# A change to a kernel

A Trainium2 kernel in Tile. Each change is traced through the code before it is run; then its result is given, and at the end why.

## The inputs

From the reference program:

~~~python
D_MODEL = 1024
BATCH = 1
SEQ = 256
DEPTH = 2
N_META = 16
D_MIX = D_MODEL
ATTN_WIDTH = D_MIX // 2
CONV_CH = D_MIX - ATTN_WIDTH
N_ATTN_HEADS = 4
V_HEAD_DIM = ATTN_WIDTH // N_ATTN_HEADS
HEAD_DIM = V_HEAD_DIM // 2
QK_WIDTH = N_ATTN_HEADS * 2 * HEAD_DIM
IN_WIDTH = 2 * QK_WIDTH + ATTN_WIDTH + 2 * CONV_CH
CONV_WIDTH = 31
D_FF = -(-8 * D_MODEL // (3 * 256)) * 256
ROPE_THETA = 10000.0
Q_BLOCK = 128
NORM_EPS = 1e-5
DEPTH_2 = 1
GDN_HEADS = 8
GDN_DK = 128
GDN_DV = 128
GDN_CONV = 4
GDN_CHUNK = 64
DIL_PATTERN = ((128, 1), (512, 4), (2048, 16))
DIL_HEADS_PER_GROUP = 4
DIL_HD = 128
DIL_BLOCK = 128
N_EXPERTS = 64
TOP_K = 8
N_GROUPS = 8
TOPK_GROUPS = 4
D_EXPERT = 256
D_SHARED = 256
ROUTE_SCALE = 2.5
MOE_TOKEN_BLOCK = 512
EPS = 1e-6
GDN_QK_W = GDN_HEADS * GDN_DK
GDN_V_W = GDN_HEADS * GDN_DV
N_DIL_GROUPS = len(DIL_PATTERN)
DIL_HEADS = N_DIL_GROUPS * DIL_HEADS_PER_GROUP
DIL_W = DIL_HEADS * DIL_HD
DIL_OUT_W = DIL_HEADS_PER_GROUP * DIL_HD
def setup_inputs(seed=0):
    out = dict(first_inputs(seed))
    for name, value in second_inputs(seed + 1).items():
        if name != "x":
            out[name + "_2"] = value
    return out
def setup_inputs(seed=0):
    import zlib
    import numpy as np
    out = dict(_drawn_inputs(seed))
    spreads = {}
    factors = {'gdn_norm_g_2': 3.454, 'dil_q_norm_g_2': 6.506, 'dil_k_norm_g_2': 4.086}
    for name, (base, spread) in spreads.items():
        noise = np.random.default_rng([zlib.crc32(name.encode()), seed]).standard_normal(out[name].shape)
        drawn = base * np.exp(spread * noise) if base else spread * noise
        out[name] = __import__('jax').numpy.asarray(drawn.astype(out[name].dtype))
    for name, factor in factors.items():
        out[name] = (out[name] * factor).astype(out[name].dtype)
    return out
~~~

## The kernel

This version passes the check below. Parts that the changes do not touch are left out, as marked.

~~~python
import math
from contextlib import ExitStack
import numpy as np
import concourse.bass as bass
import concourse.tile as tile
from concourse import mybir
from concourse._compat import with_exitstack
F32 = mybir.dt.float32
F32R = mybir.dt.float32r
I32 = mybir.dt.int32
AF = mybir.ActivationFunctionType
OP = mybir.AluOpType
NM, S, D = 16, 256, 1024
T = NM + S
QT = ((0, 16), (16, 128), (144, 128))
KC = D // 128
# ... lines 17 to 26 left out
AHEAD = 5
PR0 = 9
ORDER = ("svacpnwwww", "svacpnwwww")
GQ, GK, GV, GZ, GB, DQ, DK, DV, GA, GBB = 0, 1024, 2048, 3072, 4096, 4112, 5648, 7184, 8720, 9744
BIG = 1e6
LEAD = 6
MANY = {128: 4, 64: 22, 32: 32}
RANK = {128: LEAD, 64: LEAD + MANY[128], 32: 64 - MANY[32]}
CAP = np.array([64] * LEAD + [c for c, n in MANY.items() for _ in range(n)])
# ... lines 36 to 41 stand in the diff
    a = np.arange(128)
    c0, c1, c2, c3 = {}, {}, {}, {}
    c0["ident"] = np.eye(128)
    c0["ones"] = np.ones((128, 128))
    c0["triu"] = (a[:, None] <= a[None, :])
    p = np.zeros((128, 128))
    for m in range(128):
        if m % 64 < 32:
# ... lines 50 to 70 left out
    c3["slot"] = np.tile(np.arange(128)[None, :] + 1 - BIG, (128, 1))
# ... lines 72 to 74 left out
    for n, v in (("keyc", key), ("row", e), ("cap", CAP)):
# ... lines 76 to 85 left out
def dap(src, off, dims):
    return bass.AP(tensor=src.tensor, offset=src.offset + off, ap=dims)
def body(tc, I, out, dbg=None, stages=("b1", "mix", "moe")):
    ctx = ExitStack()
    with ctx:
        K(ctx, tc, I, out, dbg or {}).run(stages)
class K:
    def __init__(s, ctx, tc, I, out, dbg):
        s.ctx, s.tc, s.nc, s.I, s.out, s.dbg = ctx, tc, tc.nc, I, out, dbg
        nc = tc.nc
        s.nraw, s.nhi, s.late = 3, 3, False
        s.V, s.A, s.PE, s.G, s.SP = nc.vector, nc.scalar, nc.tensor, nc.gpsimd, nc.sync
        s.cp = ctx.enter_context(tc.tile_pool(name="cp", bufs=1))
        s.wp = ctx.enter_context(tc.tile_pool(name="wp", bufs=1))
        s.hp = ctx.enter_context(tc.tile_pool(name="hp", bufs=1))
        s.bp_ = [ctx.enter_context(ExitStack()) for _ in range(2)]
        s.bp = [e.enter_context(tc.tile_pool(name="bp" + n, bufs=1, side=n, reuse_waits="tile"))
                for e, n in zip(s.bp_, ("left", "right"))]
        s.xp = {}
        s.pp_ = ctx.enter_context(ExitStack())
        s.pp = s.pp_.enter_context(tc.tile_pool(name="pp", bufs=1, space=bass.MemoryType.PSUM))
# ... lines 107 to 113 left out
    def mm(s):
        return s.pm() if s.late else s.pp.tile([128, 512], F32, name="mm", bufs=3)
    def ax(s):
        return s.pm() if s.late else s.pp.tile([128, 512], F32, name="ax", bufs=3)
    def dx(s):
        return s.pp.tile([128, 512], F32, name="dx", bufs=2)
    def consts(s, pool, i):
        arr, off = BLOBS[i]
        t = pool.tile([128, arr.shape[1]], F32, name=f"blob{i}")
        s.SP.dma_start(t, s.I[f"blob{i}"])
        return {k: t[:, o:o + n] for k, (o, n) in off.items()}
    def weights(s, src, r0, nk, c0, split=True, ld=None):
        with s.tc.high_priority(offset=PRI):
            ld = ld or src.ap[-2][0]
            raw = s.wp.tile([128, 8, 256], F32, name="raw", bufs=s.nraw)
            s.SP.dma_start(raw[:, :nk], dap(src, r0 * ld + c0, [[ld, 128], [128 * ld, nk], [1, 256]]))
            if not split:
                return raw
            hi = s.wp.tile([128, 8, 256], F32R, name="hi", bufs=s.nhi)
            lo = s.wp.tile([128, 8, 256], F32R, name="lo", bufs=s.nhi)
            h2 = (nk + 1) // 2
            for a, b in ((0, h2), (h2, nk)):
                s.A.copy(hi[:, a:b], raw[:, a:b])
                s.V.tensor_tensor(lo[:, a:b], raw[:, a:b], hi[:, a:b].bitcast(F32), op=OP.subtract)
            return hi, lo
    def mm3(s, ps, w, k, c, x, kx, t0, n, start, stop):
        a, b = w[0][:, k, c:c + 128], w[1][:, k, c:c + 128]
        xh, xl = x[0][:, kx, t0:t0 + n], x[1][:, kx, t0:t0 + n]
        s.PE.matmul(ps[:, :n], a, xh, start=start, stop=False)
        s.PE.matmul(ps[:, :n], a, xl, start=False, stop=False)
        s.PE.matmul(ps[:, :n], b, xh, start=False, stop=stop)
    def block2(s, wb, x, t0, n, bank=None):
        bank = bank or s.mm
        ps = [bank(), bank()]
        tot, i = sum(nk for _, nk, _ in wb), 0
        for w, nk, k0 in wb:
            for k in range(nk):
                for p, c in zip(ps, (0, 128)):
                    s.mm3(p, w, k, c, x, k0 + k, t0, n, i == 0, i == tot - 1)
                i += 1
        return ps
    def tok2(s, w, x):
        ps = [s.mm(), s.mm()]
        for k in range(KC):
            for i, p in enumerate(ps):
# ... lines 159 to 163 left out
        return ps
    def rsqrt(s, out, in_, eps, scale):
        s.A.activation(out, in_, AF.Sqrt, bias=eps[:out.shape[0]], scale=scale)
        s.V.reciprocal(out, out)
    def columns(s, pool, to, names, eng, **kw):
        n = sum(r for _, r in names)
        pv = pool.tile([128, 128], F32, name="pv_" + names[0][0], **kw)
        po, o = {}, 0
        for nme, r in names:
            eng.dma_start(pv[o:o + r, :], dap(s.I[nme], 0, [[128, r], [1, 128]]))
# ... lines 174 to 176 left out
        s.PE.transpose(t[:, :n], pv[:n], s.C["ident"][:n, :n])
# ... lines 178 to 180 left out
    def run(s, stages):
        s.moe_next = "moe" in stages
        tc, cp, V = s.tc, s.cp, s.V
        with tc.high_priority(offset=FIRST):
            s.C = s.consts(cp, 0)
        s.eps5 = cp.tile([128, 1], F32, name="eps5")
        V.memset(s.eps5, 1e-5)
        s.eps6 = cp.tile([128, 1], F32, name="eps6")
        V.memset(s.eps6, 1e-6)
        if "b1" in stages:
            with tc.tile_pool(name="ap1", bufs=1, side="right") as s.ap:
                s.first_block()
        elif "mix" in stages:
            s.h = s.hp.tile([128, KC, T], F32, name="h", bufs=2)
            s.SP.dma_start(s.h, s.I["h_in"])
        if "h" in s.dbg:
            s.SP.dma_start(s.dbg["h"], s.h[:, :, NM:])
        if "mix" in stages:
            with tc.tile_pool(name="ap2", bufs=1, side="right", reuse_waits="tile") as s.ap:
                s.mixer()
        elif "moe" in stages:
            s.mod = cp.tile([128, 6, KC], F32, name="mod")
            s.SP.dma_start(s.mod, s.I["mod_in"])
            s.gf = cp.tile([128, KC], F32, name="gf")
            s.SP.dma_start(s.gf, s.I["gf_in"])
            s.xm = s.hp.tile([128, KC, T], F32, name="xm", tag="h", bufs=2)[:, :, :S]
            s.SP.dma_start(s.xm, s.I["xm_in"])
            with tc.tile_pool(name="ap2", bufs=1, side="right", reuse_waits="tile") as s.ap:
# ... lines 209 to 212 left out
        if "moe" in stages:
# ... lines 214 to 217 left out
            s.pp = s.ctx.enter_context(tc.tile_pool(name="pq", bufs=1, space=bass.MemoryType.PSUM, reuse_waits="tile"))
            s.ap = s.ctx.enter_context(tc.tile_pool(name="ap3", bufs=1, side="right", reuse_waits="tile"))
            s.moe()
    def norm_in(s, h, g, t0, n):
        ap, A, V = s.ap, s.A, s.V
# ... lines 223 to 235 left out
        with s.tc.high_priority(offset=200):
            s.rsqrt(r[:, sl], ss[:, :n], s.eps5, 1.0 / D)
        return (xh, xl), r
    def first_params(s):
        I, V, A, PE, ap, ident = s.I, s.V, s.A, s.PE, s.ap, s.C["ident"]
        cwr = ap.tile([124, 2, 128], F32, name="cwr", tag="sq", bufs=3)
        for l in range(2):
            s.G.dma_start(cwr[:, l, :], dap(I["conv_w"], l * CW * 512, [[128, 124], [1, 128]]))
        cw = ap.tile([128, 2, 124], F32, name="cw")
        t = s.ax()
        for l in range(2):
            PE.transpose(t[:, l * 124:(l + 1) * 124], cwr[:, l, :], ident[:124, :124])
        V.tensor_scalar(cw.rearrange("p a b -> p (a b)"), t[:, :248], 0.5, None, op0=OP.mult)
        lamv = ap.tile([128, 4, 2, 64], F32, name="lamv", tag="vf", bufs=2)
        for i, nme in enumerate(("lam_q1", "lam_k1", "lam_q2", "lam_k2")):
            s.G.dma_start(lamv[:, i], dap(I[nme], 0, [[0, 128], [64, 2], [1, 64]]))
# ... lines 252 to 263 left out
    def first_block(s):
        nc, I, V, A, PE, SP, ap, cp = s.nc, s.I, s.V, s.A, s.PE, s.SP, s.ap, s.cp
        C, ident = dict(s.C), s.C["ident"]
        xin = s.big(0, F32, (2, D))
        xm = s.big(1, F32, (D,))[:NM]
        with s.tc.high_priority(offset=FIRST):
            for o in range(0, D, D // 2):
                SP.dma_start(xin[:, :, o:o + D // 2], dap(I["x"], o, [[D, 128], [128 * D, 2], [1, D // 2]]))
            SP.dma_start(xm, I["meta_tokens"])
            P = s.columns(ap, ap, (("norm1_g", 16), ("b_glu", 16)), SP, tag="scr", bufs=3)
        h = s.hp.tile([128, KC, T], F32, name="h", bufs=2)
        for k in range(KC):
            p = s.ax()
            ks = slice(k * 128, (k + 1) * 128)
            PE.transpose(p[:, 0:NM], xm[:, ks], ident[:NM, :NM])
            for i in range(2):
                PE.transpose(p[:, NM + i * 128:NM + (i + 1) * 128], xin[:, i, ks], ident)
            V.tensor_copy(h[:, k], p[:, :T])
        s.scr, s.row = dict(tag="scr", bufs=3), dict(tag="qraw", bufs=2)
        s.nsq = dict(tag="sq", bufs=3)
        for l in range(2):
# ... lines 285 to 299 left out
            acc = sub(s1, nz, 4)
# ... lines 301 to 320 left out
            for i, (t0, n) in enumerate(((tq, nq), (0, T))):
# ... lines 322 to 324 left out
                for b in range(2):
                    w = s.weights(w_in, 0, 8, 512 * i + 256 * b)
                    for j, p in enumerate(s.block2([(w, 8, 0)], x, t0, n)):
                        raw = ap.tile([128, T], F32, name="qraw", bufs=2)
# ... lines 329 to 379 left out
                at = [s.ap.tile([128, KC * T], F32, name="at", tag=t) for t in ("xl", "xh")]
# ... lines 381 to 498 left out
            ps = [(s.mm, s.mm, s.mm, s.dx, s.dx, s.ax)[j]() for j in range(AHEAD)]
# ... lines 500 to 530 left out
            for b in range(4):
                ws = [(s.weights(I["w_down"][l], k0 * 128, nk, 256 * b), nk, k0) for k0, nk in ((0, 8), (8, 8), (16, 6))]
# ... lines 533 to 539 left out
    def ada(s):
        I, V, A, ap = s.I, s.V, s.A, s.ap
# ... lines 542 to 547 left out
        s.mod = s.cp.tile([128, 6, KC], F32, name="mod")
        s.nada = 0
    def ada_parts(s, n, ws=()):
        V, A, PE, ap = s.V, s.A, s.PE, s.ap
        mod = s.mod.rearrange("p a b -> p (a b)")
        for i in range(s.nada, s.nada + n):
# ... lines 554 to 559 left out
            row = ap.tile([128, 256], F32, name="adarow", **s.row)
# ... lines 561 to 565 left out
    def ada_ahead(s, n):
        ws = []
        for i in range(s.nada, s.nada + n):
            w = s.ap.tile([128, KC, 256], F32, name="wada", tag=("xh", "xl")[len(ws) % 2])
            src = s.I["w_ada_2"][0]
# ... lines 571 to 574 left out
    def mix_begin(s):
        P, V, cp = s.P2, s.V, s.cp
# ... lines 577 to 581 left out
        A, PE, hs = s.A, s.PE, slice(NM, T)
# ... lines 583 to 587 left out
    def mixer(s):
        nc, I, V, A, PE, SP, ap, cp = s.nc, s.I, s.V, s.A, s.PE, s.SP, s.ap, s.cp
        s.C2 = s.consts(ap, 2)
        C, C2, ident = s.C, s.C2, s.C["ident"]
# ... lines 592 to 599 left out
        P, mod, h = s.P2, s.mod, s.h
# ... lines 601 to 609 left out
        with s.tc.high_priority(offset=PRI):
# ... lines 611 to 617 left out
        xh = ap.tile([128, KC, S], F32R, name="hh")
        xl = ap.tile([128, KC, S], F32R, name="hl")
        x = (xh, xl)
        for k in range(KC):
# ... lines 622 to 624 left out
            last = V.scalar_tensor_tensor(xl[:, k], t, mod[:, 0, k:k + 1], xh[:, k].bitcast(F32), op0=OP.add, op1=OP.subtract)
# ... lines 626 to 652 left out
        V.tensor_tensor(yb[1], ybf, yb[0].bitcast(F32), op=OP.subtract)
# ... lines 654 to 666 left out
        for b in range(4):
            sg = []
# ... lines 669 to 702 left out
    def gdn_scalars(s, x, w_in):
        I, V, A, PE, ap = s.I, s.V, s.A, s.PE, s.ap
        raw = ap.tile([128, KC, 16], F32, name="wba", tag="scr", bufs=3)
        hi = ap.tile([128, KC, 16], F32R, name="wbah", tag="scr", bufs=3)
# ... lines 707 to 710 left out
        V.tensor_tensor(lo, raw, hi.bitcast(F32), op=OP.subtract)
# ... lines 712 to 728 left out
        V.tensor_scalar(beta, beta, 1.0, None, op0=OP.add)
# ... lines 730 to 733 left out
        V.tensor_scalar(g, g, 0.0, None, op0=OP.max)
        V.tensor_scalar(u, e, 1.0, None, op0=OP.add)
        V.scalar_tensor_tensor(e, u, -1.0, e, op0=OP.add, op1=OP.subtract)
        V.tensor_tensor(g, g, e, op=OP.subtract)
        A.activation(u, u, AF.Ln)
        V.tensor_tensor(g, g, u, op=OP.add)
# ... lines 740 to 751 left out
    def gdn_in(s, x, w_in, grp):
        V, A, PE, ap, C = s.V, s.A, s.PE, s.ap, s.C
# ... lines 754 to 760 left out
        for kind, c0 in enumerate((GK, GV, GQ)):
            for b in range(HG // 2):
                w = s.weights(w_in, 0, 8, c0 + 128 * h0 + 256 * b)
                for j, p in enumerate(s.block2([(w, 8, 0)], x, 0, S)):
                    hd = 2 * b + j
                    ct = (c0 // 128) + h0 + hd
                    acc = ap.tile([128, S], F32, name="cacc", tag="sc", bufs=6)
# ... lines 768 to 782 left out
    def gdn(s, pre, grp, ypre):
        V, A, PE, ap = s.V, s.A, s.PE, s.ap
        C, C2, ident = s.C, s.C2, s.C["ident"]
# ... lines 786 to 796 left out
        for c in range(2):
# ... lines 798 to 800 left out
            for hd in range(HG):
                PE.transpose(p[:, 128 * hd:128 * hd + 128], kf[:, hd, cs], ident)
# ... lines 803 to 806 left out
        for c in range(2):
# ... lines 808 to 810 left out
            V.tensor_tensor(kn[:, c], p3, rk[:, c, :, None].to_broadcast([128, HG, 128]), op=OP.mult)
            V.tensor_tensor(kb[:, c], kn[:, c], per(gs["beta"], c), op=OP.mult)
            p = s.ax()
            for hd in range(HG):
                PE.transpose(p[:, 128 * hd:128 * hd + 128], vf[:, hd, cs], ident)
            V.tensor_tensor(vb[:, c], p.rearrange("p (a b) -> p a b", b=128), per(gs["beta"], c), op=OP.mult)
            p = s.ax()
            for hd in range(HG):
                PE.transpose(p[:, 128 * hd:128 * hd + 128], kb[:, c, hd], ident)
            A.copy(qkb[:, :, c, 1, :], p.rearrange("p (a b) -> p a b", b=128))
# ... lines 821 to 825 left out
        for c in range(2):
            dt = ap.tile([128, HG, 128], F32, name="DT", tag="wT")
            p = s.ax()
            for hd in range(HG):
                PE.matmul(p[:, 128 * hd:128 * hd + 128], gs["g"][:, c, h0 + hd:h0 + hd + 1].to_broadcast([128, 128]),
# ... lines 831 to 835 left out
            for hd in range(HG):
                p = s.ax()
                PE.matmul(p[:, :256], kf[:, hd, 128 * c:128 * c + 128], qkb[:, hd, c], start=True, stop=True)
                V.scalar_tensor_tensor(AQ[:, 2 * hd + c], p[:, :256].rearrange("p (a b) -> p a b", a=2),
                                       rk[:, c, hd:hd + 1], dt[:, hd:hd + 1, :].to_broadcast([128, 2, 128]),
# ... lines 841 to 846 left out
        for lev in (1, 2, 4, 8, 16):
# ... lines 848 to 854 left out
            V.tensor_tensor(U, v3(p), C2[f"lev{lev}"][:, None, :].to_broadcast([128, NU, 32]), op=OP.mult)
            if lev == 1:
                V.tensor_tensor(X, eye[:, None, :].to_broadcast([128, NU, 32]), U, op=OP.subtract)
# ... lines 858 to 866 left out
        G = s.G
        G.memset(inv, 0.0)
        Y, X64 = inv[:, :, :128], inv[:64, :, 128:]
        for q in range(4):
            r = slice(32 * q, 32 * q + 32)
            A.copy(Y[r, :, r], Yp[r])
# ... lines 873 to 875 left out
        for b in range(2):
# ... lines 877 to 885 left out
            if b == 0:
                for u in range(NU):
                    PE.matmul(pu[ri, 32 * u:32 * u + 32], Yp[ri, u], U[ri, u], start=True, stop=True)
                A.copy(X64[0:32, :, 0:32], X[0:32])
                A.copy(X64[32:64, :, 32:64], X[32:64])
# ... lines 891 to 897 left out
        A.copy(U2[hi_], v3(p, 64)[hi_])
# ... lines 899 to 909 left out
        A.copy(u1, b3(p))
# ... lines 911 to 914 left out
        A.copy(st, b3(p))
# ... lines 916 to 919 left out
        A.copy(o[:, 0], b3(p))
# ... lines 921 to 924 left out
        A.activation(wT, b3(p), AF.Copy, scale=-1.0)
# ... lines 926 to 930 left out
        for hd in range(HG):
# ... lines 932 to 934 left out
            A.copy(vn[:, hd], p[:, :128])
# ... lines 936 to 947 left out
        V.tensor_tensor(so, so, rq, op=OP.mult)
        for c in range(2):
            V.tensor_tensor(o[:, c], o[:, c], so[:, c, :, None].to_broadcast([128, HG, 128]), op=OP.mult)
            p = s.ax()
            for hd in range(HG):
                PE.transpose(p[:, 128 * hd:128 * hd + 128], o[:, c, hd], ident)
            A.activation(ypre[:, hsl, 128 * c:128 * c + 128], b3(p), AF.Copy, scale=s.P2["gdn_norm_g_2"])
    def dilated(s, x, w_in, pair, yb):
        nc, I, V, A, PE, ap = s.nc, s.I, s.V, s.A, s.PE, s.ap
        C2, ident = s.C2, s.C["ident"]
# ... lines 958 to 960 left out
        for kind, (c0, dst) in enumerate(((DK, kf), (DQ, qf), (DV, None))):
            for g in range(3):
                w = s.weights(w_in, 0, 8, c0 + 512 * g + 256 * pair)
                for i, p in enumerate(s.tok2(w, x)):
                    if kind == 2:
                        A.copy(vt[:, g, i], p[:, :256])
# ... lines 967 to 974 left out
                    V.tensor_tensor(tk, p3, ss[:, :, None].to_broadcast([128, 2, 128]), op=OP.mult)
                    pt = s.dx()
                    for j in range(2):
                        PE.transpose(pt[:, 128 * j:128 * j + 128], tk[:, j], ident)
# ... lines 979 to 981 left out
        for j in range(2):
            for i in range(2):
# ... lines 984 to 986 left out
                ps = [s.dx() for _ in range(i + 1)]
                for g in range(3):
                    o = g * nk
                    PE.matmul(ps[o // 512][:, o % 512:o % 512 + nk], qf[:, g, j, 128 * i:128 * i + 128],
                              kf[:, g, j, :nk], start=True, stop=True)
                mk = C2["dil"]
                if i:
                    V.tensor_tensor_reduce(pr[:, :512], ps[0], mk[:, :512], 1.0, -3e38, OP.add, OP.max, st[:, 0:1])
                    V.tensor_tensor_reduce(pr[:, 512:], ps[1][:, :256], mk[:, 512:], 1.0, st[:, 0:1], OP.add, OP.max,
                                           st[:, 1:2])
                else:
                    V.tensor_tensor_reduce(pr[:, :384].rearrange("p (a b) -> p a b", a=3),
                                           ps[0][:, :384].rearrange("p (a b) -> p a b", a=3),
# ... lines 1000 to 1002 left out
                A.activation(pr[:, :3 * nk], pr[:, :3 * nk], AF.Exp, bias=st[:, 2:3], accum_out=st[:, 3:4])
                V.reciprocal(st[:, 3:4], st[:, 3:4])
                pT = ap.tile([128, 768], F32, name="dpT", tag="dpT", bufs=1)
                for o in range(0, 3 * nk, 512):
                    n = min(512, 3 * nk - o)
                    p = s.dx()
                    for b in range(0, n, 128):
                        PE.transpose(p[:, b:b + 128], pr[:, o + b:o + b + 128], ident)
                    A.copy(pT[:, o:o + n], p[:, :n])
# ... lines 1012 to 1018 left out
        for i in range(2):
            p = s.dx()
            for j in range(2):
                PE.transpose(p[:, 128 * j:128 * j + 128], yt[:, i, j], ident)
            A.copy(yb[:, 2 * pair:2 * pair + 2, 128 * i:128 * i + 128], p[:, :256].rearrange("p (a b) -> p a b", a=2))
    def score_begin(s):
        ap, PE = s.ap, s.PE
        s.C3 = s.consts(s.cp, 3)
        s.wr = [ap.tile([128, 4, 64], F32, name="wr", tag="sc", bufs=6) for _ in range(2)]
        for i, w in enumerate(s.wr):
            s.SP.dma_start(w, dap(s.I["w_router_2"], 512 * 64 * i, [[64, 128], [128 * 64, 4], [1, 64]]))
        s.rb = s.cp.tile([128, 64], F32, name="rb")
        s.SP.dma_start(s.rb, dap(s.I["router_bias_2"], 0, [[0, 128], [1, 64]]))
        p = s.ax()
        for k in range(KC):
            PE.matmul(p[:, :64], s.mod[:, 3, k:k + 1].to_broadcast([128, 128]), s.wr[k // 4][:, k % 4],
                      start=(k == 0), stop=(k == KC - 1))
# ... lines 1036 to 1042 stand in the diff
        sq = ap.tile([128, S], F32, name="msq", tag="sc", bufs=6)
        A.activation(sq, xm[:, k], AF.Square)
        for i, p in enumerate(s.sst):
            PE.matmul(p[:, 0:1], sq[:, 128 * i:128 * i + 128], s.C["ones"][:, 0:1], start=(k == 0), stop=(k == KC - 1))
        xg = s.xg[:, k]
        A.activation(xg, xm[:, k], AF.Copy, scale=s.gf[:, k:k + 1])
        for i, p in enumerate(s.lg):
            PE.matmul(p[:, :64], xg[:, 128 * i:128 * i + 128], s.wr[k // 4][:, k % 4], start=(k == 0),
# ... lines 1051 to 1057 stand in the diff
        s.sc = s.cp.tile([128, 2, 64], F32, name="scores")
        for i in range(2):
            last = V.scalar_tensor_tensor(s.sc[:, i], s.lg[i][:, :64], rt[:, i:i + 1], s.br, op0=OP.mult, op1=OP.add)
        s.scored = A.activation(s.sc, s.sc, AF.Sigmoid)
        s.h2t = s.hp.tile([128, KC, T], F32, name="h2t", tag="h", bufs=2)
        s.h2t = s.h2t.rearrange("p a b -> p (a b)")[:, :2 * D].rearrange("p (a b) -> p a b", a=2)
        for b, bank in ((0, s.mm), (1, s.ax)):
            for i in range(2):
                p = bank() if i or not b else s.mm()
                for j in range(4):
                    PE.transpose(p[:, 128 * j:128 * j + 128], s.xg[:, 4 * b + j, 128 * i:128 * i + 128], s.C["ident"])
                js = slice(512 * b, 512 * b + 512)
                with s.tc.issue_after(last.ins):
                    V.scalar_tensor_tensor(s.h2t[:, i, js], p, rt[:, i:i + 1], s.b2[:, js], op0=OP.mult, op1=OP.add)
        with s.tc.issue_after(s.scored.ins):
            A.activation(s.cp.tile([128, 1], F32, name="early"), s.eps6, AF.Silu)
    def pm(s):
        return s.pp.tile([128, 512], F32, name="pm", bufs=4)
    def accbank(s, i):
        return s.pp.tile([128, 512], F32, name=f"acc{i}")
    def moe(s):
        nc, I, V, A, PE, SP, ap, cp, tc = s.nc, s.I, s.V, s.A, s.PE, s.SP, s.ap, s.cp, s.tc
# ... lines 1080 to 1092 stand in the diff
        hth = ap.tile([128, 2, 8, 128], F32R, name="hth")
        htl = ap.tile([128, 2, 8, 128], F32R, name="htl")
        for b in range(2):
            for i in range(2):
                src = s.h2t[:, i, 512 * b:512 * b + 512].rearrange("p (q k) -> p k q", k=8)
                A.copy(hth[:, i, :, 64 * b:64 * b + 64], src)
                V.tensor_tensor(htl[:, i, :, 64 * b:64 * b + 64], src, hth[:, i, :, 64 * b:64 * b + 64].bitcast(F32),
                                op=OP.subtract)
        s.ht = (hth, htl)
        with tc.high_priority(offset=PRI):
            cw = s.parts_of(s.cw[:, :, :LEAD], "cwp")
            g = s.gather([(64, pos[:, :, i:i + 2], cw[:, :, i:i + 2]) for i in (0, 2)])
            s.order()
# ... lines 1106 to 1111 stand in the diff
                    if lead:
                        a, b = lead.pop(0)
                        with tc.high_priority(offset=EARLY):
                            more.append((s.load(range(a, b)), (c2, pos[:, :, a:b], cw[:, :, a:b])))
                        continue
                    r = at[c2]
                    at[c2] = e = r + 128 // c2
# ... lines 1119 to 1134 stand in the diff
        res = s.hp.tile([128, KC, T], F32, name="res", tag="h", bufs=2)
        res = res.rearrange("p a b -> p (a b)")[:, :2 * D].rearrange("p (a b) -> p a b", a=2)
        for j in range(2):
            js = slice(512 * j, 512 * j + 512)
            A.copy(res[:, 0, js], s.acc[0][j])
            V.tensor_copy(res[:, 1, js], s.acc[1][j])
            for i in range(2):
                s.store(res, i, j)
        s.overflow(res)
    def store(s, res, i, j):
        s.SP.dma_start(dap(s.out, 128 * i * D + 512 * j, [[D, 128], [1, 512]]), res[:, i, 512 * j:512 * j + 512])
    def spread(s, i, bank, to):
        for b in range(2):
            p = bank()
            for j in range(4):
                s.PE.matmul(p[:, 128 * j:128 * j + 128], s.mod[:, i, 4 * b + j:4 * b + j + 1].to_broadcast([128, 128]),
                            s.C["ident"], start=True, stop=True)
            s.A.copy(to[:, 512 * b:512 * b + 512], p)
        return to
    def residual(s):
        s.acc = [[s.accbank(2 * i + j) for j in range(2)] for i in range(2)]
        for i in range(2):
            for j in range(2):
                for k in range(4):
                    s.PE.matmul(s.acc[i][j][:, 128 * k:128 * k + 128], s.xm[:, 4 * j + k, 128 * i:128 * i + 128],
                                s.C["ident"], start=(k == 0), stop=False)
    def route(s, sc, rb):
        V, PE, ap, C, C3 = s.V, s.PE, s.ap, s.C, s.C3
# ... lines 1163 to 1166 left out
        V.tensor_tensor(sel2, sc, rb[:, None, :].to_broadcast([128, 2, 64]), op=OP.add)
# ... lines 1168 to 1172 left out
        a = gsc[:, :, None, :].to_broadcast([128, 2, 8, 8])
        b = gsc[:, :, :, None].to_broadcast([128, 2, 8, 8])
        V.tensor_tensor(gt, a, b, op=OP.is_equal)
        V.tensor_tensor(gt.rearrange("p a b c -> p a (b c)"), gt.rearrange("p a b c -> p a (b c)"),
                        C3["tri8"][:, None, :].to_broadcast([128, 2, 64]), op=OP.mult)
        V.tensor_tensor(srt, a, b, op=OP.is_gt)
        V.tensor_tensor(gt, gt, srt, op=OP.add)
        V.tensor_reduce(gsc, gt, axis=mybir.AxisListType.X, op=OP.add)
        V.tensor_scalar(gsc, gsc, -3.0, 0.0, op0=OP.add, op1=OP.max)
        V.scalar_tensor_tensor(sel, gsc[:, :, :, None].to_broadcast([128, 2, 8, 8]), NEG, sel, op0=OP.mult, op1=OP.add)
# ... lines 1183 to 1187 left out
        V.tensor_tensor(M, rep, sel2, op=OP.not_equal)
        cw = ap.tile([128, 2, 64], F32, name="cwt")
        V.tensor_tensor(cw, sc, M, op=OP.mult)
        sm = ap.tile([128, 2], F32, name="sm")
        V.tensor_reduce(sm, cw, axis=mybir.AxisListType.X, op=OP.add)
        V.reciprocal(sm, sm)
        V.tensor_scalar(sm, sm, 2.5, None, op0=OP.mult)
        V.tensor_tensor(cw, cw, sm[:, :, None].to_broadcast([128, 2, 64]), op=OP.mult)
# ... lines 1196 to 1198 left out
    def places(s, M, n, ps):
        V, PE, C = s.V, s.PE, s.C
        pos = s.ap.tile([128, 2, n], F32, name=f"pos{n}")
        for i, p in enumerate(ps):
# ... lines 1203 to 1207 left out
    def order(s):
        V, A, PE, ap, C, C3, M = s.V, s.A, s.PE, s.ap, s.C, s.C3, s.M
        bank = s.pm()
# ... lines 1211 to 1224 left out
        V.tensor_scalar(P, C3["slot"][:64, :64], st[:, 2:3], None, op0=OP.is_equal)
        PE.matmul(t, C3["row"][:64], P, start=True, stop=True)
        s.ids = ap.tile([1, 64], I32, name="ids")
        V.tensor_copy(s.ids, t)
        Ms = ap.tile([128, 2, 64], F32, name="Ms", tag="hp", bufs=2)
        for src in (M, s.cw):
            for i in range(2):
                PE.transpose(bank[:64, 128 * i:128 * i + 128], src[:, i], C["ident"])
            sT = ap.tile([64, 256], F32, name="osT", tag="sil", bufs=2)
            A.copy(sT, bank[:64, :256])
# ... lines 1235 to 1237 left out
            if src is M:
                A.copy(Ms, got)
# ... lines 1240 to 1242 left out
    def wtile(s, tag):
        if tag == "h":
            return s.hp.tile([128, KC, T], F32, name="we", tag=tag, bufs=2).rearrange("p a b -> p (a b)")[:, :2048]
        pool, n = (s.xp[tag], 3) if tag in s.xp else (s.ap, 1) if tag == "xc" else (s.wp, 3)
        return pool.tile([128, 2048], F32, name="we", tag=tag, bufs=n)
    def load(s, es, tag=None):
        I, SP = s.I, s.SP
        out = [[] for _ in es]
        for n, k in (("gate", 8), ("up", 8), ("down", 2)):
            for e, ts in zip(es, out):
                s.nw = getattr(s, "nw", -1) + 1
                i = s.nw - len(RING0)
# ... lines 1255 to 1261 stand in the diff
                    src = src.rearrange("(p k) f -> p k f", k=k)
                d = SP.dma_start(t, src)
# ... lines 1264 to 1283 stand in the diff
            for j in range(2):
                for k in range(KC):
                    PE.matmul(p[:, 256 * j:256 * j + 256], w[:, k, 128 * j:128 * j + 128], h2[:, k],
                              start=(k == 0), stop=(k == KC - 1))
            p = p.rearrange("p (a b) -> p a b", a=2)
            if m:
# ... lines 1290 to 1302 stand in the diff
        s.V.tensor_tensor(t[:, :, :, 1], cw, t[:, :, :, 0].bitcast(F32), op=OP.subtract)
        return t
    def last_on(s, eng):
        e = eng.engine
        return next(i for i in reversed(s.nc.cur_bb.bb.instructions) if i.engine == e)
    def gather(s, parts):
        return s.gather_end(s.gather_begin(parts))
    def gather_begin(s, parts):
        V, PE, ap = s.V, s.PE, s.ap
        oh = ap.tile([128, 2, 256], F32R, name="oh", tag="oh", bufs=2)
        for ps, (c, pos, _) in enumerate(parts):
            ne = 128 // c
            V.tensor_tensor(oh[:, :, 128 * ps:128 * ps + 128].rearrange("p a (b c) -> p a b c", c=c),
                            pos[:, :, :, None].to_broadcast([128, 2, ne, c]),
                            s.C3["slot"][:, None, None, :c].to_broadcast([128, 2, ne, c]), op=OP.is_equal)
        xT = ap.tile([128, 8, 256], F32, name="xT")
        s.gather_rows(oh, xT, 0, 4)
        return oh, xT, parts
    def gather_end(s, g):
        oh, xT, parts = g
        s.gather_rows(oh, xT, 4, 8)
        return [(c, cw, oh, xT, 128 * ps) for ps, (c, _, cw) in enumerate(parts)]
    def gather_rows(s, oh, xT, a, b):
        for k in range(a, b, 2):
            p = s.pm()
            for kk in range(2):
                for i in range(2):
                    for h in range(2):
                        s.PE.matmul(p[:, 256 * kk:256 * kk + 256], s.ht[h][:, i, k + kk], oh[:, i],
                                    start=(i == 0 and h == 0), stop=(i == 1 and h == 1))
            s.A.copy(xT[:, k:k + 2], p.rearrange("p (a b) -> p a b", a=2))
    def slots(s, part):
        V, A, PE, ap = s.V, s.A, s.PE, s.ap
        c, cw, oh, _, o = part
        ne = 128 // c
        p = s.pm()
        for i in range(2):
            PE.matmul(p[:, 256:256 + 2 * ne], oh[:, i, o:o + 128], cw[:, i].rearrange("p a b -> p (a b)"),
                      start=(i == 0), stop=(i == 1))
        for i in range(2):
            PE.matmul(p[:, 128 * i:128 * i + 128], oh[:, i, o:o + 128], s.identr, start=True, stop=True)
        ohT = ap.tile([128, 256], F32R, name="ohT", bufs=2)
        A.copy(ohT, p[:, :256])
        cs = ap.tile([128, 1], F32, name="cs", bufs=2)
        for e in range(ne):
# ... lines 1348 to 1354 stand in the diff
        ne = 128 // c
        segs = [slice(c * e, c * e + c) for e in range(ne)]
        ohT, cs = s.slots(part)
        gu = s.pm()
        for m in range(2):
            for k in range(8):
                for w, sg in zip(ws, segs):
                    mm = PE.matmul(gu[sg, 256 * m:256 * m + 256], xT[:, k, o + sg.start:o + sg.stop], w[m][:, k],
                                   start=(k == 0), stop=(k == 7))
# ... lines 1364 to 1374 stand in the diff
        V.scalar_tensor_tensor(hp.rearrange("p k q -> p q k"), sil.rearrange("p (q k) -> p q k", k=2), cs,
                               gu[:, 256:].rearrange("p (q k) -> p q k", k=2), op0=OP.mult, op1=OP.mult)
        p = s.pm()
        for k in range(2):
            tr = PE.transpose(p[:, 128 * k:128 * k + 128], hp[:, k], ident)
        hT = ap.tile([128, 2, 128], F32, name="hT", bufs=2)
# ... lines 1381 to 1386 stand in the diff
                for w, sg in zip(ws, segs):
                    PE.matmul(py[sg], hT[:, k, sg], w[2][:, k, 512 * j:512 * j + 512], start=(k == 0),
                              stop=(k == 1))
            yh = ap.tile([128, 512], F32R, name="yh", bufs=2)
            yl = ap.tile([128, 512], F32R, name="yl", bufs=2)
            y = ap.tile([128, 512], F32, name="y", bufs=2)
            V.tensor_tensor(y, py, s.gt2[:, 512 * j:512 * j + 512], op=OP.mult)
            A.copy(yh, y)
            V.tensor_tensor(yl, y, yh.bitcast(F32), op=OP.subtract)
            s.ys.append((j, ohT, yh, yl, last))
        return g
    def add_up(s, ys=None):
        if ys is None:
            ys, s.ys = s.ys, []
        for j, ohT, yh, yl, fin in ys:
            for i in range(2):
                oT = ohT[:, 128 * i:128 * i + 128]
                s.PE.matmul(s.acc[i][j], oT, yh, start=False, stop=False)
                s.PE.matmul(s.acc[i][j], oT, yl, start=False, stop=fin)
    def further(s):
        V, A, PE, ap, C3, C, st = s.V, s.A, s.PE, s.ap, s.C3, s.C, s.st
        p = s.pm()
        PE.matmul(p[:64, 0:1], s.P, st[:, 0:1], start=True, stop=True)
        PE.matmul(p[:64, 1:2], s.P, C3["row"][:64], start=True, stop=True)
# ... lines 1411 to 1415 left out
        p = s.pm()
# ... lines 1417 to 1422 left out
        it = ap.tile([64, 2, 64], F32, name="fit", tag="sil", bufs=2)
# ... lines 1424 to 1428 left out
        p = s.pm()
        PE.matmul(p[:, 0:64], st[:, 1:2].to_broadcast([64, 128]), it[:, 0], start=True, stop=True)
        PE.matmul(p[:, 64:128], C3["row"][:64].to_broadcast([64, 128]), it[:, 0], start=True, stop=True)
# ... lines 1432 to 1436 left out
        V, ap = s.V, s.ap
        eq = ap.tile([128, 64], F32, name="peq")
        V.tensor_scalar(eq, s.C3["slot"][:, :64], r, None, op0=OP.is_equal)
# ... lines 1440 to 1445 left out
        V.tensor_scalar(po, po, move, None, op0=OP.subtract)
    def overflow(s, res):
        nc, V, A, PE, ap, tc, SP, I = s.nc, s.V, s.A, s.PE, s.ap, s.tc, s.SP, s.I
        ident = s.C["ident"]
# ... lines 1450 to 1452 left out
        with tc.For_i(0, n, 1):
            oneh = ap.tile([128, 64], F32, name="voneh")
            V.tensor_scalar(oneh, s.C3["slot"][:, :64], cnt, None, op0=OP.is_equal)
# ... lines 1456 to 1466 left out
            w = s.load([rv], "raw")[0]
            oh = ap.tile([128, 2, 64], F32, name="voh", tag="oh", bufs=2)
            V.tensor_tensor(oh, po.to_broadcast([128, 2, 64]), s.C3["slot"][:, None, :64].to_broadcast([128, 2, 64]),
                            op=OP.is_equal)
            p = s.pm()
            for k in range(8):
                for i in range(2):
                    for h in range(2):
                        PE.matmul(p[:, 64 * k:64 * k + 64], s.ht[h][:, i, k].bitcast(F32), oh[:, i],
                                  start=(i == 0 and h == 0), stop=(i == 1 and h == 1))
            xT = ap.tile([128, 8, 64], F32, name="vxT", tag="xT")
            A.copy(xT, p.rearrange("p (a b) -> p a b", a=8))
            p = s.pm()
            for i in range(2):
                PE.matmul(p[:64, 256:257], oh[:, i], co[:, i], start=(i == 0), stop=(i == 1))
            for i in range(2):
                PE.transpose(p[:64, 128 * i:128 * i + 128], oh[:, i], ident)
            ohT = ap.tile([64, 256], F32, name="vohT", tag="ohT", bufs=2)
            A.copy(ohT, p[:64, :256])
            cs = ap.tile([64, 1], F32, name="vcs")
            V.tensor_copy(cs, p[:64, 256:257])
            gu = s.pm()
# ... lines 1489 to 1491 left out
            sil = ap.tile([64, 256], F32, name="vsil", tag="sil", bufs=2)
            A.activation(sil, gu[:64, :256], AF.Silu)
            hp = ap.tile([64, 2, 128], F32, name="vhp", tag="hp", bufs=2)
            V.scalar_tensor_tensor(hp.rearrange("p k q -> p q k"), sil.rearrange("p (q k) -> p q k", k=2), cs,
                                   gu[:64, 256:].rearrange("p (q k) -> p q k", k=2), op0=OP.mult, op1=OP.mult)
            p = s.pm()
            for k in range(2):
                PE.transpose(p[:, 64 * k:64 * k + 64], hp[:, k], ident[:64, :64])
            hT = ap.tile([128, 2, 64], F32, name="vhT", tag="hT", bufs=2)
            A.copy(hT, p[:, :128].rearrange("p (a b) -> p a b", a=2))
            for j in range(2):
                js = slice(512 * j, 512 * j + 512)
                py = s.pm()
# ... lines 1505 to 1507 left out
                A.copy(y, py[:64])
                for i in range(2):
                    p = s.pm()
                    PE.matmul(p, ohT[:, 128 * i:128 * i + 128], y, start=True, stop=True)
                    t = ap.tile([128, 512], F32, name="fin", tag="yh", bufs=2)
                    V.tensor_tensor(t, p, s.gt2[:, js], op=OP.mult)
# ... lines 1514 to 1520 left out
def kernel(**inputs):
# ... lines 1522 to 1525 left out
    arrays.update({f"blob{i}": b for i, (b, _) in enumerate(BLOBS)})
# ... lines 1527 to 1533 left out
~~~

## The check

Each version is built for the chip and then run in the instruction-level simulator with its race detector on. The run must end, and the outputs must be finite and agree with the reference within bounds. A version can fail by a data race, a semaphore race, a deadlock, NaN or inf, wrong values, a read of memory that it has not written, or a refusal by the build. The simulator fills memory that was never written with NaN and refuses most reads of bytes that still belong to an earlier tile. Tile gives a tile its slot at its first write; tiles of one tag take their slots in the order in which the code first writes them, while other ready work may be reordered; a deadlock over slots is found when the kernel is built.

## Change 1, to the kernel above

~~~diff
--- before.py
+++ after.py
@@ -36,6 +36,7 @@
 PASSES = (64,) * (LEAD // 2) + (32, 64, 128, 64, 32, 64) * 3 + (32, 64, 128, 32, 64)
 RING = ("xa",) * 3 + ("raw",) * 3 + ("hi",) * 3 + ("lo",) * 3 + ("xb",) * 3 + ("xc",)
 RING0 = RING + ("h", "h")
+SHARED = 8
 HG = 4
 def blobs():
     f = np.float32
@@ -1036,7 +1037,7 @@
         s.br = s.cp.tile([128, 64], F32, name="br")
         s.A.copy(s.br, p[:, :64])
         s.b2 = s.spread(3, s.ax, ap.tile([128, D], F32, name="b2", tag="hl"))
-        s.xg = s.wp.tile([128, KC, S], F32, name="xg", tag="raw", bufs=s.nraw)
+        s.xg = ap.tile([128, KC, S], F32, name="xg", tag="hh")
         s.lg, s.sst = (s.dx(), s.dx()), (s.ax(), s.ax())
     def score_tile(s, xm, k):
         ap, A, PE = s.ap, s.A, s.PE
@@ -1051,7 +1052,7 @@
                       stop=(k == KC - 1))
     def scores(s):
         V, A, PE = s.V, s.A, s.PE
-        s.rt = rt = s.cp.tile([128, 2], F32, name="rt")
+        rt = s.cp.tile([128, 2], F32, name="rt")
         for i in range(2):
             A.activation(rt[:, i:i + 1], s.sst[i][:, 0:1], AF.Sqrt, bias=s.eps6, scale=1.0 / D)
         V.reciprocal(rt, rt)
@@ -1080,13 +1081,11 @@
         C, C3, ident = s.C, s.C3, s.C["ident"]
         s.sent, s.ys = [], []
         with tc.high_priority(offset=EARLY):
-            sh = s.load(["sh"])[0]
             ws = s.load([0, 1]) + s.load([2, 3])
         s.gt2 = s.spread(5, s.pm, ap.tile([128, D], F32, name="gt2"))
         s.identr = ap.tile([128, 128], F32R, name="identr")
         A.copy(s.identr, ident)
         s.residual()
-        sg = s.shared_in(*sh)
         with tc.high_priority(offset=2 * PRI):
             s.route(s.sc, s.rb)
             pos = s.places(s.M, LEAD, [s.pm()[:, :LEAD] for _ in range(2)])
@@ -1106,6 +1105,8 @@
         at, lead, ready = dict(RANK), [(i, i + 2) for i in range(4, LEAD, 2)], [(ws[:2], g[0]), (ws[2:], g[1])]
         n = len(PASSES)
         for j, c in enumerate(PASSES):
+            if j == SHARED:
+                sh = s.load(["sh"])[0]
             if j % 2 == 0:
                 more = []
                 for c2 in PASSES[j + 2:j + 4]:
@@ -1119,16 +1120,12 @@
                     with tc.issue_after(s.sent[-2].ins):
                         regs = [SP.value_load(s.ids[0:1, i:i + 1], min_val=0, max_val=63) for i in range(r, e)]
                     more.append((s.load(regs), (c2, s.pos[:, :, r:e], s.cws[:, :, r:e])))
-            w, part = ready[j % 2]
-            following = None
-            if j % 2:
-                if more:
-                    following = lambda: s.gather([p for _, p in more])
-            else:
-                following = None
-            g = s.expert_pass(w, part, j + 1 == n, following, down=(lambda: s.shared_out(sg, sh[2])) if j == 0 else None)
-            if j % 2:
-                ready = [(w, p) for (w, _), p in zip(more, g or ())]
+            (w, part), after = ready[j % 2], j % 2 and more
+            g = s.expert_pass(w, part, j + 1 == n, [p for _, p in more] if after else ())
+            if after:
+                ready = [(w, p) for (w, _), p in zip(more, g)]
+            if j == SHARED + 1:
+                s.shared(*sh)
             if j == 14:
                 s.further()
         s.add_up()
@@ -1255,7 +1252,8 @@
                 t = s.wtile(tag or (RING0[s.nw] if i < 0 else RING[i % len(RING)])).rearrange("p (k f) -> p k f", k=k)
                 if isinstance(e, str):
                     f = 2048 // k
-                    src = dap(I[f"w_sh_{n}_2"], 0, [[f, 128], [128 * f, k], [1, f]])
+                    src = dap(I[f"w_sh_{n}_2"], 0, [[8 * f, 128], [f, 8], [1, f]] if k == 8 else
+                              [[f, 128], [128 * f, k], [1, f]])
                 else:
                     w = I[f"w_exp_{n}_2"][0]
                     src = w[e] if isinstance(e, int) else w[bass.ds(e, 1)].rearrange("o a b -> (o a) b")
@@ -1264,20 +1262,19 @@
                 ts.append(t)
         s.sent.append(d)
         return out
-    def shared_in(s, wsg, wsu, wsd):
-        V, A, PE, G, ap = s.V, s.A, s.PE, s.G, s.ap
-        p = s.pm()
-        for i in range(2):
-            PE.matmul(p[:, 128 * i:128 * i + 128], s.rt[:, i:i + 1].to_broadcast([128, 128]), s.C["ident"],
-                      start=True, stop=True)
-        row = ap.tile([128, S], F32, name="rrow", tag="sil", bufs=2)
-        A.copy(row, p[:, :S])
-        h2 = s.xg
-        for k in range(KC):
-            G.tensor_tensor(h2[:, k], h2[:, k], row, op=OP.mult)
-            A.activation(h2[:, k], h2[:, k], AF.Identity, bias=s.mod[:, 3, k:k + 1])
-        for k in range(2):
-            G.tensor_tensor(wsd[:, k], wsd[:, k], s.gt2, op=OP.mult)
+    def shared(s, wsg, wsu, wsd):
+        V, A, PE, ap = s.V, s.A, s.PE, s.ap
+        h2 = s.hp.tile([128, KC, T], F32, name="h2", tag="h", bufs=2)[:, :, :S]
+        for k in range(0, KC, 2):
+            ps = [s.pm(), s.pm()]
+            for p, t in zip(ps, s.ht):
+                for kk in range(2):
+                    for i in range(2):
+                        PE.transpose(p[:, 256 * kk + 128 * i:256 * kk + 128 * i + 128], t[:, i, k + kk].bitcast(F32),
+                                     s.C["ident"])
+            ps = [p.rearrange("p (a b) -> p a b", a=2) for p in ps]
+            A.copy(h2[:, k:k + 2], ps[0])
+            V.tensor_tensor(h2[:, k:k + 2], ps[1], h2[:, k:k + 2], op=OP.add)
         sg = ap.tile([128, 2, S], F32, name="shg", tag="y", bufs=2)
         for m, w in enumerate((wsg, wsu)):
             p = s.pm()
@@ -1290,13 +1287,13 @@
                 V.tensor_tensor(sg, p, sg, op=OP.mult)
             else:
                 A.activation(sg, p, AF.Silu)
-        return sg
-    def shared_out(s, sg, wsd):
+        for k in range(2):
+            V.tensor_tensor(wsd[:, k], wsd[:, k], s.gt2, op=OP.mult)
         for i in range(2):
             for j in range(2):
                 for k in range(2):
-                    s.PE.matmul(s.acc[i][j], sg[:, k, 128 * i:128 * i + 128], wsd[:, k, 512 * j:512 * j + 512],
-                                start=False, stop=False)
+                    PE.matmul(s.acc[i][j], sg[:, k, 128 * i:128 * i + 128], wsd[:, k, 512 * j:512 * j + 512],
+                              start=False, stop=False)
     def parts_of(s, cw, name):
         t = s.ap.tile([128, 2, cw.shape[2], 2], F32R, name=name)
         s.A.copy(t[:, :, :, 0], cw)
@@ -1348,7 +1345,7 @@
             sg = slice(c * e, c * e + c)
             V.tensor_reduce(cs[sg], p[sg, 256 + 2 * e:258 + 2 * e], axis=mybir.AxisListType.X, op=OP.add)
         return ohT, cs
-    def expert_pass(s, ws, part, last, following, down=None):
+    def expert_pass(s, ws, part, last, following):
         V, A, PE, ap, tc = s.V, s.A, s.PE, s.ap, s.tc
         ident = s.C["ident"]
         c, _, _, xT, o = part
@@ -1364,11 +1361,9 @@
         g = None
         ys, s.ys = s.ys, []
         with tc.issue_after(mm.ins):
-            if down:
-                down()
             s.add_up(ys[:1])
             if following:
-                g = following()
+                g = s.gather_begin(following)
         sil = ap.tile([128, 256], F32, name="sil", bufs=2)
         A.activation(sil, gu[:, :256], AF.Silu)
         hp = ap.tile([128, 2, 128], F32, name="hp", bufs=2)
@@ -1381,6 +1376,8 @@
         A.copy(hT, p[:, :256].rearrange("p (a b) -> p a b", a=2))
         with tc.issue_after(tr.ins):
             s.add_up(ys[1:])
+            if following:
+                g = s.gather_end(g)
         for j in range(2):
             py = s.pm()
             for k in range(2):
~~~

### Trace

1. The diff, hunk by hunk.
- `SHARED = 8` is a new constant.
- `xg` moves from pool `wp`, tag "raw", to `ap`, tag "hh".
- `s.rt` becomes local `rt`.
- `moe` drops the early `s.load(["sh"])` and `shared_in`.
- The pass loop loads "sh" at j = 8 and calls `s.shared(*sh)` after pass 9. `following` becomes a list of parts.
- `load` reads shared gate and up rows in another order.
- `shared` rebuilds `h2` from `s.ht` in `hp` tag "h", uses `pm` banks and tag "y", scales `wsd` on VectorE and adds into `s.acc`.
- `expert_pass` loses `down` and splits the gather into begin and end.

2. Is "hh" free when `xg` is first written? `xh` is `[128, KC, S]` F32R under name "hh", 8 KiB per partition, and `xg` has the same size. Its partner `xl` is "hl". `b2`, tag "hl", is written in `score_begin` just before `xg`, in the passing code too, so the old "hl" tile must be finished there. `mm3` reads `x[0]` and `x[1]` together, so readers of `xh` end with readers of `xl`. Whether a hidden line puts another tile in "hh" cannot be seen (lines 626 to 702); nothing printed does.

3. Does anything read `xg` after `ap2` closes? Its readers are the `lg` matmuls and the transposes in `scores`, which read `s.xg` into `h2t`. The only reader in `moe` was `shared_in`, now removed. The same holds for `s.rt`: its printed reader `self.rt` matmul went with `shared_in`, and `scores` uses `rt` throughout.

4. Ring positions. RING has 3+3+3+3+3+1 = 16 entries and RING0 has 18. The first four experts take tiles 0 to 11: xa, raw, hi, lo. At j = 0 the lead pair (4, 6) takes 12 to 17: xb, xb, xb, xc, h, h. The two "h" tiles follow `xm` and `h2t`, whose last readers are `residual` and the `hth`/`htl` split. Both come earlier in the code and need no weight. `raw` no longer waits for `xg`.

5. Can the "sh" load close a cycle? PASSES holds 3 + 18 + 5 = 26 entries. Passes 8 and 9 (c = 64, 32) load 6 + 12 tiles at j = 6. At j = 8 come 3 "sh" tiles, then pass 10 (64, 6 tiles) and pass 11 (128, 3 tiles). Each of these ring tiles waits on the one 16 back. The "sh" tiles wait on tiles of passes 8 and 9, whose passes do not need "sh". Passes 10 and 11 lie 3 to 11 tiles after the start of "sh", so they do not wait on it. Pass 12, loaded at j = 10, does reach the "sh" slots, and `shared` stands before pass 10 in code and reads nothing later. Every wait points backwards.

6. `s.sent[-2]`: at j = 0 the list is ws0, ws1, lead, so [-2] is ws1, as in the old list with "sh" in front. At j = 8 [-2] is first pass 9's load and then the "sh" load. Both are issued before the `value_load`, so the index is valid and no edge points forward.

7. Control flow. `ready[j % 2]` unpacks to `(w, part)`. For even j `after` is 0 and `()` is passed; `g` stays None unused. At j = 1 `after` is the two-entry list, `gather_begin` receives `(c, pos, cw)` triples, and `gather_end` returns two 5-tuples, matching `c, _, _, xT, o = part`. At j = 24 `PASSES[26:28]` is empty, so at j = 25 `after` is [] and `ready` is kept. `sh` is bound at 8 and used at 9.

8. Split gather. `xT` has one buffer. The begin half (k = 0, 2) writes it after the gate/up matmuls, the last readers of the old `xT` for both passes of the pair. The end half writes k = 4, 6 of the same tile, so all eight rows are written before pass j + 1 reads. The `pm` order is slots, gu, two gather banks, tr, two gather banks, py, py, on four slots. `tr` needs the slots bank, freed by the `ohT` and `cs` reads. The second gather pair needs `gu` and a copied gather bank; `gu` is freed by `hp`, which precedes `tr`. `py` waits only on copied banks. Could the second pair be held by something it blocks itself? `gu`'s reader is already done when `tr` can run, so no.

9. Layout of `h2`. `hth[:, i, k, 64b+q]` holds channel 512b + 8q + k, that is 8Q + k with Q = 64b + q. Transposing `t[:, i, k + kk]` puts channel 8Q + k on partition Q. The new source `[[8f,128],[f,8],[1,f]]`, f = 256, gives row 8p + k; its last row is 1023, within 1024. Products pair the same channels. Down keeps row 128k + p, and `sg[:, j]` has hidden unit 128j + p, so these match as well. hi + lo restores `h2t`.

10. Operands of `shared`. `ps` takes two banks per turn, with columns 256kk + 128i covering 0 to 511, all written. The hi/lo tiles are viewed as F32 with an F32 identity. `V.tensor_tensor(h2, ps[1], h2)` has one PSUM input; the Trainium skill's "PSUM — Partial Sum Buffer" allows at most one. `A.copy` writes `h2` first, and the tensor dependency orders the add. ScalarE and VectorE read different banks. GpSimd is no longer used here.

11. Slots in `shared`. `h2` comes third in "h" after the two weight tiles of pass 2, long released, and before `res`. With T = 272 the tile is cut to 256 columns, and only those are read. `sg` in "y" has 512 floats, the size of `y`; pass 9's `y` tiles are freed by the `yh`/`yl` work. The held `yh`/`yl` of `s.ys` are not needed by `shared`. The `pm` tiles are each read before the next turns need them.

12. Accumulation. `residual` sets start on k = 0 of every bank. The shared matmuls use start=False, so on banks with written bits they add, as the same page says. The final stop comes with `fin` in the last pass, after j = 9. In the gate/up bank the second group's start clears bits only after the first group has ended, and data stays. `wsd` is scaled by `gt2` once: the old multiply in `shared_in` is gone. Expert outputs get `gt2` separately.

13. Space. `rrow` shared "sil", `xg` replaces an equal tag, and `h2` has the size of "h"; nothing grows.

14. Weighing. The riskiest new access is `xg` in "hh"; it is closed by `b2` already taking "hl", whose old tile is read in step with "hh", except for hidden users. The ring with "sh" inserted has only backward waits, and the layout agrees. The forecast is a pass, with a slot deadlock over "hh" as the remaining doubt.

Verdict before the run: it passes the check (chance of passing: 85 in 100).

### Result

The version passed the check. It also gave the right result on a Trainium2 chip.

## Why change 1 passed

A near version deadlocked:

~~~text
DeadlockException: Deadlock detected!
Tile oh_15250 (needed by I-15251, InstTensorTensor from kernel.py::1310) is waiting for a slot of tag 'oh' (without tag= or offset=, a tile's tag is its name) of pool 'ap3' (bufs=2); all of that tag's slots are held by oh_14564, oh_14961.
Tile we_14397 (needed by I-14398, InstDMACopy from kernel.py::1259) is waiting for a slot of tag 'hi' of pool 'wp' (bufs=3); all of that tag's slots are held by we_14329, we_14331, we_14395.
Tile we_14698 (needed by I-14699, InstDMACopy from kernel.py::1259) is waiting for a slot of tag 'raw' of pool 'wp' (bufs=3); all of that tag's slots are held by we_14389, we_14391, we_14393.
[cut]
~~~

From that version to this one:

~~~diff
--- before.py
+++ after.py
@@ -1106,4 +1106,6 @@
         n = len(PASSES)
         for j, c in enumerate(PASSES):
+            if j == SHARED:
+                sh = s.load(["sh"])[0]
             if j % 2 == 0:
                 more = []
@@ -1119,10 +1121,10 @@
                         regs = [SP.value_load(s.ids[0:1, i:i + 1], min_val=0, max_val=63) for i in range(r, e)]
                     more.append((s.load(regs), (c2, s.pos[:, :, r:e], s.cws[:, :, r:e])))
-            if j == SHARED:
-                s.shared(*s.load(["sh"])[0])
             (w, part), after = ready[j % 2], j % 2 and more
             g = s.expert_pass(w, part, j + 1 == n, [p for _, p in more] if after else ())
             if after:
                 ready = [(w, p) for (w, _), p in zip(more, g)]
+            if j == SHARED + 1:
+                s.shared(*sh)
             if j == 14:
                 s.further()
~~~

The order of ring loads and passes could most easily have broken. Once the ring has gone round (`RING0` adds two "h" tiles to the first lap), every `we` tile of the pass loop reuses the slot of the tile 16 back, since `RING` has 16 entries. Count pass 8's tiles as 0 to 5 and pass 9's as 6 to 17. In this version `sh = s.load(["sh"])[0]` comes first at j = 8, so its tiles are 18 to 20 and wait for 2 to 4, all pass 8's. `s.shared(*sh)` runs under `if j == SHARED + 1`, after `expert_pass` for 8 and 9, so nothing it needs is behind it.

The near version loaded passes 10 and 11 first (18 to 26), making "sh" 27 to 29, which wait for 11 to 13, pass 9's tiles. It then called `s.shared(*s.load(["sh"])[0])` before passes 8 and 9. The gate matmul of `shared` first writes a `pm` bank; tiles of one tag are first written in code order, so the `pm` banks of passes 8 and 9 follow it, while its gate tile waits for tile 11, which the up matmuls of pass 9 must first read. The message fits: `we_14397` waits in tag 'hi', `we_14698` in 'raw', and `oh_15250` for an `oh` slot that unfinished passes hold. The message does not name the passes, but the ring positions do: pass 8's gate tiles and pass 9's last three tiles are in 'hi', pass 9's tiles 12 to 14 are in 'raw', and the next 'raw' tile is 28, the "sh" up tile. So `we_14698` is a "sh" tile, and `we_14397` is tile 16, a down tile of pass 9 that waits for a gate tile of pass 8. The slot rule comes from the check's text, the counts from the code.

The trace in hindsight. The forecast was right, and step 5 decided it. Step 5 is false in "The "sh" tiles wait on tiles of passes 8 and 9": they wait on tiles 2 to 4, pass 8's only. Its conclusion stands. Step 3 is false in "`self.rt` matmul": the printed reader is `s.rt[:, i:i + 1]`. Step 14 ranked `xg` in "hh" as the riskiest access, while the near version's deadlock lay in the placing of "sh" and `shared`. Step 2 rested partly on left-out lines; the pass settles its doubt about a hidden user of "hh" as far as the build and check go, and the correct chip result agrees.

To carry over. When an extra load joins a shared ring of weight tiles, count which earlier tile each new one replaces, and check that the code consuming the load stands after the pass that frees that tile, since its other tags, such as PSUM banks, are also first written in code order.
